# A change to a kernel

A Trainium2 kernel in raw Bass. Each change is traced through the code before it is run; then its result is given, and at the end why.

## The inputs

From the reference program:

~~~python
D_MODEL = 2048
BATCH = 1
SEQ = 512
DEPTH = 1
CHUNK = 64
N_PREV_CHUNKS = 8
BAND = N_PREV_CHUNKS + 1
REL_CLIP = 128
A_HEADS = 8
A_HEAD_DIM = 128
A_WIDTH = A_HEADS * A_HEAD_DIM
LRU_WIDTH = 512
LRU_BLOCKS = 8
LRU_BLOCK_DIM = LRU_WIDTH // LRU_BLOCKS
CONV_WIDTH = 4
LRU_C = 8.0
N_MEM = 256
C_HEADS = 4
C_HEAD_DIM = 128
C_WIDTH = C_HEADS * C_HEAD_DIM
MIX_WIDTH = A_WIDTH + LRU_WIDTH + C_WIDTH
IN_WIDTH = 3 * A_WIDTH + 2 * LRU_WIDTH + C_WIDTH
N_BRANCHES = 3
PEER_HEADS = 8
N_KEYS = 128
N_EXPERTS = N_KEYS * N_KEYS
PEER_QDIM = 256
PEER_HALF = PEER_QDIM // 2
PEER_TOPK = 16
TOK_BLOCK = 128
EPS = 1e-6
NEG = -1e30
kernel_name = "hybrid_chunk_attn_rglru_memxattn_peer"
~~~

The reference program's inputs, by name, type and shape:

~~~text
x: float32 [1, 512, 2048]
mem: float32 [1, 256, 2048]
norm1_g: float32 [2048]
w_in: float32 [2048, 4608]
attn_q_norm_g: float32 [128]
attn_k_norm_g: float32 [128]
rel_bias: float32 [8, 257]
conv_w: float32 [4, 512]
conv_b: float32 [512]
lru_wa: float32 [8, 64, 64]
lru_ba: float32 [512]
lru_wx: float32 [8, 64, 64]
lru_bx: float32 [512]
lru_lambda: float32 [512]
mem_norm_g: float32 [2048]
w_mem_kv: float32 [2048, 1024]
xq_norm_g: float32 [128]
xk_norm_g: float32 [128]
w_gate: float32 [2048, 6144]
b_gate: float32 [6144]
w_branch: float32 [2048, 2048]
w_o: float32 [2048, 2048]
norm2_g: float32 [2048]
w_peer_q: float32 [2048, 2048]
peer_keys: float32 [8, 2, 128, 128]
peer_u: float32 [16384, 2048]
peer_v: float32 [16384, 2048]
~~~

## The kernel

This version passes the check below. Parts that the changes do not touch are left out, as marked.

~~~python
from contextlib import ExitStack
import concourse.bass as bass
import numpy as np
from concourse import mybir
F32 = mybir.dt.float32
U32 = mybir.dt.uint32
F32R = mybir.dt.float32r
ALU = mybir.AluOpType
ACT = mybir.ActivationFunctionType
AX_X = mybir.AxisListType.X
P = 128
D = 2048
KC = D // P
S = 512
# ... lines 15 to 19 left out
HC = 4
# ... lines 21 to 90 left out
    before, behind, n = [[] for _ in range(NH)], [[] for _ in range(NH)], 2
# ... lines 92 to 101 left out
def parts_split(n, half=1):
    return n + 1 if isinstance(n, int) and n < R_V else 2 * n - R_V + half + 1
class Steps:
    def __init__(self, eng, sem):
        self.eng, self.sem, self.start, self.n, self.turn, self.per = eng, sem, 0, 0, None, 0
# ... lines 107 to 115 left out
    def wait(self, n=None):
        n = self.start + (self.n if n is None else n)
        self.eng.wait_ge(self.sem, n if self.turn is None else self.turn * self.per + n)
def hybrid_block(nc, x_t, mem_t, g1, g2, gmem, head_g, w_memk, w_memv, w_qk, w_lru_in, w_v, rel_rev,
                 lru_w, lru_vec, w_mix, b_gate, w_o, w_pq, keys, w_exp, u_rows, v_rows, out_t):
    ctx = ExitStack()
    with ctx:
        def sb(name, shape, dt=F32):
            return ctx.enter_context(nc.sbuf_tensor(name, shape, dt))
        def sem(name):
            return ctx.enter_context(nc.semaphore(name))
        ones = sb("ones", [P, P])
# ... lines 128 to 140 left out
        QM, KV, QC, GL, XL = 0, 4096, 12288, 14336, 16384
        MK, MV, TZ, Z = 18448, 19472, 20496, 22544
        base = -(-nc.sbuf_base // 64) * 64
        def place(name, kib, dims, dt=F32):
            return nc.alloc_sbuf_tensor_at(name, [P, *dims], dt, offset=base + int(kib * 1024))
# ... lines 146 to 148 left out
        arena = place("arena", 96, [Z + 4096])
# ... lines 150 to 185 left out
        x_idx = place("x_idx", 200.25, [NX])
        x_both = place("x_both", 202.875, [NX, 2], U32)
        x_w = place("x_w", 200.3125, [NX])
        x_dot = place("x_dot", 200.375, [NX])
        x_act = place("x_act", 200.4375, [NX])
        x_more = place("x_more", 202.8125, [NX])
        x_sel = place("x_sel", 202.75, [NX])
        ident_r = place("ident_r", 203, [P], F32R)
        def at(offset, *dims):
            n = int(np.prod(dims))
            v = arena[:, offset:offset + n]
            if len(dims) == 1:
                return v
            names = "abcd"[:len(dims)]
            return v.rearrange(f"p ({' '.join(names)}) -> p {' '.join(names)}", **dict(zip(names[1:], dims[1:])))
        memT = at(QM, KC, MEM)
        xsq = at(KV, KC, S)
        msq = at(QC, KC, MEM)
        qT = at(QM, HA, S)
        kT = at(KV, HA, S)
        vA = at(KV + 4096, TT, HA * DH)
        qkc = at(QC, HC, S)
        gl = at(GL, LC, S)
        xl = at(XL, LC, S + TAPS - 1)
        mk = at(MK, HC, MEM)
        mv = at(MV, MT, HC * DH)
        rt = [at(Z + 1024 * i, S) for i in range(2)]
        sq = [at(Z + 1024 * i + 512, S) for i in range(2)]
        lw = at(TZ, 2, LC, P)
        xc = at(KV + 4096, LC, S)
        rg = at(KV + 6144, LC, S)
# ... lines 217 to 222 stand in the diff
        s_sb = [at(Z + s_at[TT] * e, s_at[TT]) for e in range(2)]
        pT = [at(Z + 2 * s_at[TT] + (0, 512, 896, 1152)[kt], (TT - kt) * P) for kt in range(TT)]
        pTc = [at(Z + 2 * s_at[TT] + 512 * kt, S) for kt in range(MT)]
        qs = [at(XL + 512 * e, S) for e in range(2)]
        vs = [at(XL + 1024 + 512 * e, TT, DH) for e in range(2)]
        merged = at(KV, KC, S)
        sig = at(Z, 3, S)
        branches = [qT[:, k, :] for k in range(HA)] + [gl[:, k, :] for k in range(LC)] + [qkc[:, k, :] for k in range(HC)]
        branch_hi = [mix_hi[k // 12][:, k % 12, :] for k in range(KC)]
        branch_lo = [mix_lo[w][:, k, :] for w, n in enumerate((HA, LC, HC)) for k in range(n)]
        rtx = at(Z + 2048, S)
        sumsq = at(Z, S)
        sqx = at(Z + 512, S)
        rt2 = at(Z + 1024, S)
        h2 = [at(Z + 1536 + 512 * i, S) for i in range(2)]
        kys = at(QC, 2 * PH, NKEYS)
        qp = at(GL, SLOTS, S)
        sc = at(XL, SLOTS, TT, NKEYS)
        sv = at(MK, 2, 2, TT, TOPK)
        si = at(MK + 256, 2, 2, TT, TOPK).bitcast(U32)
        fpos = at(MK + 512, TT, TOPK).bitcast(U32)
        fa = at(MK + 576, TT * TOPK).bitcast(U32)
        fb = at(MK + 640, TT * TOPK).bitcast(U32)
        fv = at(MK + 704, TT, TOPK)
        ires = at(MK + 768, TT, TOPK)
        jres = at(MK + 832, TT, TOPK)
        cand = at(Z, TT, TOPK, TOPK)
        pick = at(Z + 1024, 2, TT * TOPK, TOPK)
        route = at(TZ, 3, TT, PH, TOPK)
        gmx = at(MV, TT * PH)
        gsum = at(MV + 32, TT * PH)
        grec = at(MV + 64, TT * PH)
        routeT = at(XL, 3, TM)
        bank = [ctx.enter_context(nc.psum_tensor(f"bank{i}", [P, S], F32)) for i in range(8)]
# ... lines 257 to 273 left out
        h_made, h_high = sem("h_made"), sem("h_high")
# ... lines 275 to 280 left out
        head_sq, head_ss, head_rt, head_ok = sem("head_sq"), sem("head_ss"), sem("head_rt"), sem("head_ok")
# ... lines 282 to 296 left out
                self.exped = sem(f"{n}_exped")
                self.probs = sem(f"{n}_probs")
                self.turned = sem(f"{n}_turned")
                self.probsT = sem(f"{n}_probsT")
                self.mixed = sem(f"{n}_mixed")
                self.out = sem(f"{n}_out")
        at_a, at_c = Attention("band"), Attention("cross")
        qc_sq, qc_ss, qc_rt, qc_ok = sem("qc_sq"), sem("qc_ss"), sem("qc_rt"), sem("qc_ok")
        gl_gelu, gl_ok = sem("gl_gelu"), sem("gl_ok")
        gate_ok, y_used, merged_ok = sem("gate_ok"), sem("y_used"), sem("merged_ok")
        x2_ok, x2_sq, x2_sum = sem("x2_ok"), sem("x2_sq"), sem("x2_sum")
        h2_ready = sem("h2_ready")
        h2_made, h2_hi = sem("h2_made"), sem("h2_hi")
        raw_in = [sem(f"raw_in{i}") for i in range(2)]
        split_hi, split_lo = sem("split_hi"), sem("split_lo")
        third_hi, third_lo, last_sq = sem("third_hi"), sem("third_lo"), sem("last_sq")
        keys_in, pq_copied, pq_scores, sc_copied, sc_free = (
            sem("keys_in"), sem("pq_copied"), sem("pq_scores"), sem("sc_copied"), sem("sc_free"))
        g_shift, g_exp, route_ok, route_tr, route_copied = (
            sem("g_shift"), sem("g_exp"), sem("route_ok"), sem("route_tr"), sem("route_copied"))
        ident_ok, tok_mm, tok_copied = sem("ident_ok"), sem("tok_mm"), sem("tok_copied")
        acc_zero, gath_col, gath_free, gath_gelu, gath_act = (
            sem("acc_zero"), sem("gath_col"), sem("gath_free"), sem("gath_gelu"), sem("gath_act"))
        x_ready, x_put, x_mm, x_copied, x_spread = (
            sem("x_ready"), sem("x_put"), sem("x_mm"), sem("x_copied"), sem("x_spread"))
        gath_in = [sem(f"gath_in{i}") for i in range(4)]
        tail_tr, tail_added = sem("tail_tr"), sem("tail_added")
        oh_i, oh_a, oh_b = sem("oh_i"), sem("oh_a"), sem("oh_b")
        tab_mm, tab_copied = sem("tab_mm"), sem("tab_copied")
        tab_out = [sem(f"tab_out{i}") for i in range(2)]
        gel_out = [sem(f"gel_out{i}") for i in range(2)]
# ... lines 328 to 334 stand in the diff
        def cross_s(e, q):
            return s_sb[e][:, MEM * q:MEM * (q + 1)]
        def head_place(t, k):
            return arena[:, bass.ds((4 * t + k) * S + (t // 4) * (QC - 2 * HA * S), S)]
        def landed(eng, tile):
            eng.wait_ge(slot_in[tile % SLOTS], 16 * (tile // SLOTS + 1))
        block = ctx.enter_context(nc.Block())
        @block.sync
        def _(sync):
            def load(tile, src):
                if tile >= SLOTS:
                    sync.wait_ge(tile_done, tile - SLOTS + 1)
                slot = ring[tile % SLOTS][:, :, :].rearrange("p a b -> p (a b)")
                sync.dma_start(slot, src).then_inc(slot_in[tile % SLOTS], 16)
            def row(w, n):
                return w[bass.ds(n, 1)].rearrange("a p n -> p (a n)")
            for q in range(4):
                sync.dma_start(memT[:, 4 * q:4 * q + 4, :], mem_t[:, 4 * q:4 * q + 4, :]).then_inc(mem_in[q], 16)
            load(0, w_memk[0])
            for q in range(4):
                sync.dma_start(xT[:, 4 * q:4 * q + 4, :], x_t[:, 4 * q:4 * q + 4, :]).then_inc(x_in[q], 16)
            for k in range(1, HC):
                load(T_MK + k, w_memk[k])
            for k in range(4):
                load(T_MV + k, w_memv[k])
            def load_half(slot, src):
                sync.dma_start(ring[slot][:, :, :].rearrange("p a b -> p (a b)"), src).then_inc(pair_in[slot], 16)
            for k in range(2):
                sync.wait_ge(tile_done, T_MV + k + 1)
                load_half(k, w_lru_in[k])
            def load_pairs(w, split, first, turns):
# ... lines 366 to 388 left out
            def load_tile(n, src, slot, number=None):
                sync.wait_ge(split_lo, n - 1 if number is None else number)
# ... lines 391 to 503 left out
        def _(pool):
            nc.gpsimd.memset(ident[:, :], 0.0).then_inc(pool_step, 1)
            pool.iota(iota[:, :], [[1, P]], base=0, channel_multiplier=0,
                      allow_small_or_imprecise_dtypes=True).then_inc(const_made, 1)
            pool.wait_ge(pool_step, 1)
            pool.affine_select(out=ident[:, :], in_=ident[:, :], compare_op=ALU.not_equal, fill=1.0, base=0,
# ... lines 510 to 512 left out
            def low_part(slot, number):
                for q in range(4):
                    part = slice(4 * q, 4 * q + 4)
                    pool.wait_ge(quarter_hi, 4 * number + q + 1)
                    nc.gpsimd.tensor_tensor(p_lo[:, part, :], ring[slot][:, part, :], p_hi[:, part, :].bitcast(F32),
                                            ALU.subtract).then_inc(quarter_lo, 1)
# ... lines 519 to 534 left out
            def fill_low(i):
# ... lines 536 to 538 left out
                nc.gpsimd.tensor_tensor(p_lo[:, part, :], ring[number % 2][:, part, :], p_hi[:, part, :].bitcast(F32),
                                        ALU.subtract).then_inc(quarter_lo, 1)
# ... lines 541 to 579 left out
                pool.wait_ge(x2_sum, c + 1)
                xk = xT[:, bass.ds(c, 1), :].rearrange("p a s -> p (a s)")
                nc.gpsimd.tensor_tensor(sqx, xk, xk, ALU.mult).then_inc(x2_sq, 1)
                pool.wait_ge(x2_sq, c + 1)
                nc.gpsimd.tensor_tensor(sumsq, sumsq, sqx, ALU.add).then_inc(x2_sum, 1)
            with pool.Fori(0, KC // 2 - 1) as t:
                for k in range(2):
                    low_part(1 - k, 2 * t + S_WO + 1 + k)
                    add_square(2 * t + k)
            low_part(1, S_WO + KC - 1)
            add_square(KC - 2)
            def low(n, b):
                pool.wait_ge(split_hi, n + 1)
                nc.gpsimd.tensor_tensor(w_lo[b][:, :, :], ring[b][:, :, :], w_hi[b][:, :, :].bitcast(F32),
                                        ALU.subtract).then_inc(split_lo, 1)
            pool.wait_ge(split_lo, 3)
            low(3, 1)
            with pool.Fori(2, R_DVE // 2) as t:
                for b in range(2):
                    low(2 * t + b, b)
            low(R_DVE - 1, (R_DVE - 1) % 2)
            pool.wait_ge(x_ready, 2)
            for k in range(NS):
                part, of = slice(NX * k, NX * k + NX), slice(NX * k, NX * k + NX)
                pool.dma_start(x_idx[part, :], x_of[P - NX:, of]).then_inc(x_put, 16)
                pool.dma_start(x_w[part, :], x_wof[P - NX:, of]).then_inc(x_put, 16)
            def column(index, i, b):
                nc.gpsimd.tensor_copy(g_col[b][:, :], index[:, bass.ds(i, 1), :].rearrange("p a h -> p (a h)")).then_inc(gath_col, 1)
            def gather(first, rows, index, t, following=None):
                for b in range(4):
                    pool.wait_ge(gath_col, 4 * t + b + 1 + first)
# ... lines 611 to 617 stand in the diff
                        column(index, 4 * t + b + 2, (b + 2) % 4)
                    else:
                        column(following, b - 2, b - 2)
            def gather_all(first, rows, index, count, following, begin=0):
                with pool.Fori(begin, count // 4 - 1) as t:
                    gather(first, rows, index, t)
                gather(first, rows, index, count // 4 - 1, following)
            pool.wait_ge(x_copied, 4)
            pool.dma_start(x_dram, x_h[0:NX, :]).then_inc(x_spread, 16)
            pool.wait_ge(x_put, 32 * NS)
            pool.wait_ge(x_spread, 16)
            pool.wait_ge(tab_out[1], 16 * (NTB // 2))
            pool.wait_ge(x_ready, 5)
            pool.wait_ge(gath_free, 1)
            for b in range(2):
                column(g_both, b, b)
            gather(0, half_rows[0], g_both, 0)
            for k in range(NS):
                pool.dma_start(x_tok[NX * k:NX * k + NX, :, :], x_dram.rearrange("p (a n) -> p a n", a=KC)
                               ).then_inc(x_spread, 16)
            gather_all(0, half_rows[0], g_both, PAIRS, x_both, 1)
            gather_all(PAIRS, half_rows[0], x_both, NX, g_both)
            gather_all(ROWS_U, half_rows[1], g_both, PAIRS, x_both)
            gather_all(ROWS_U + PAIRS, half_rows[1], x_both, NX, x_both)
        @block.scalar
        def _(act_e):
            def f(out, in_, func=ACT.Copy, **kw):
                return nc.scalar.activation(out, in_, func, **kw)
            for dst, src in ((vecs[:, 0:KC], g1), (vecs[:, KC:2 * KC], g2), (vecs[:, 2 * KC:], gmem),
                             (hgain[:, :], head_g), (bgate[:, :], b_gate), (lvec[:, :, :], lru_vec)):
                act_e.dma_start(dst, src).then_inc(vec_in, 16)
# ... lines 649 to 663 left out
            def head_root(n, width, number):
                act_e.wait_ge(head_ss, number)
                f(rt[n % 2][:, 0:width], bank[4 + n % 2][:, 0:width], ACT.Sqrt, scale=1.0 / DH,
                  bias=eps[:, 0:1]).then_inc(head_rt, 1)
            for k in range(HC):
                act_e.wait_ge(tile_done, T_MK + k + 1)
                f(mk[:, k, :], bank[k][:, 0:MEM]).then_inc(acc_copied, 1)
                if k >= 2:
                    act_e.wait_ge(head_ss, k - 1)
                f(sq[k % 2][:, 0:MEM], bank[k][:, 0:MEM], ACT.Square).then_inc(head_sq, 1)
# ... lines 674 to 684 left out
            for c in range(KC):
                act_e.wait_ge(h_made, c + 1)
                f(norm_hi[:, c, :], hT[:, c, :]).then_inc(h_high, 1)
            def high_part(slot, number, tiles, used, quarters=range(4)):
                act_e.wait_ge(pair_in[slot], 16 * tiles)
                for q in quarters:
                    if q < 3:
                        act_e.wait_ge(part_used, 3 * number + q - 2)
                    else:
                        act_e.wait_ge(tile_done, used)
                    part = slice(4 * q, 4 * q + 4)
                    f(p_hi[:, part, :], ring[slot][:, part, :]).then_inc(quarter_hi, 1)
# ... lines 697 to 700 left out
            act_e.wait_ge(tile_done, T_MV + 4)
            for m in range(MT):
                f(mv[:, m, :], bank[2 + m][:, :]).then_inc(v_copied, 1)
            high_part(1, 1, 1, T_LRU + 1)
            act_e.wait_ge(vec_in, 16 * 6)
            act_e.wait_ge(lam_abs, 1)
            f(sp[:, 1, :], sp[:, 0, :], ACT.Exp, scale=-1.0).then_inc(lam_exp, 1)
            def two_ahead(n, quarters=range(4)):
                high_part(n % 2, n + 2 - T_LRU, (n - T_LRU) // 2 + 2, n + 2, quarters)
            act_e.wait_ge(xl_zero, 1)
            for k in range(LC):
                act_e.wait_ge(tile_done, T_LRU + k + 1)
                f(xl[:, k, TAPS - 1:], bank[k][:, :]).then_inc(lin_copied, 1)
                two_ahead(T_LRU + k)
            act_e.wait_ge(h_ready, KC)
            def gate_pair(p):
                side = p // 2
                for k in (2 * (p % 2), 2 * (p % 2) + 1):
                    act_e.wait_ge(lru_mm, LC * side + k + 1)
                    if side and k == 0:
                        act_e.wait_ge(conv_ok, LC)
                    f((rg, ig)[side][:, k, :], bank[6 + k % 2][:, :], ACT.Sigmoid, bias=lvec[:, 5 + side, k:k + 1]
                      ).then_inc(lru_sig, 1)
                if side == 0:
                    act_e.wait_ge(sp_ok, 1)
                    for k in (2 * p, 2 * p + 1):
                        act_e.wait_ge(lru_sig, k + 1)
                        f(rg[:, k, :], rg[:, k, :], ACT.Tanh, scale=sp[:, 5, k:k + 1]).then_inc(lru_tanh, 1)
            for t in range(N_QK // 4):
                for k in range(4):
                    act_e.wait_ge(tile_done, 4 * t + T_QK + k + 1)
# ... lines 732 to 739 stand in the diff
                        gate_pair(k)
# ... lines 741 to 747 stand in the diff
            for half in range(2):
                for n in range(3):
                    two_ahead(T_V + 4 * half + n)
                act_e.wait_ge(tile_done, T_V + 4 * half + 4)
                for m in range(TT):
                    f(vA[:, m, 512 * half:512 * half + 512], bank[4 * half + m][:, :]).then_inc(v_copied, 1)
                if half == 0:
                    two_ahead(T_V + 3)
            def exps(h):
                e = h % 2
                for i in range(TT):
                    if h < HA:
                        q = ORDER[i]
                        act_e.wait_ge(at_a.shifted, TT * h + i + 1)
                        f(band_s(e, q), band_s(e, q), ACT.Exp, bias=nmax[:, e, q:q + 1],
                          accum_out=ssum[:, e, q:q + 1]).then_inc(at_a.exped, 1)
                    else:
                        act_e.wait_ge(at_c.shifted, TT * (h - HA) + (i + 1 if i < 2 else TT))
                        f(cross_s(e, i), cross_ps[i], ACT.Exp, bias=nmax[:, e, i:i + 1], scale=SCALE,
                          accum_out=ssum[:, e, i:i + 1]).then_inc(at_c.exped, 1)
            def copies(h):
                if h <= HA:
                    act_e.wait_ge(at_a.mixed, h)
                else:
                    act_e.wait_ge(at_c.mixed, h - HA)
                if h < HA:
                    for kt in range(TT):
                        act_e.wait_ge(at_a.turned, TT * h + (TT if kt else 1))
                        f(pT[kt], t_ps[kt]).then_inc(at_a.probsT, 1)
                else:
                    for kt in range(MT):
                        act_e.wait_ge(at_c.turned, MT * (h - HA) + (MT if kt else 1))
                        f(pTc[kt], bank[4 + kt][:, :]).then_inc(at_c.probsT, 1)
            def fill_high(i):
                number, k = S_QC + 1 + i // 4, i // 4
                high_part(number % 2, number, number // 2 + 1, T_LRU + number, (i % 4,))
# ... lines 784 to 808 left out
            def next_tile(c, b, quarters=range(4)):
                high_part((b + 1) % 2, 4 * c + S_MIX + b + 1, 2 * c + (S_MIX + b + 1) // 2 + 1, 4 * c + T_MIX + b + 1,
                          quarters)
# ... lines 812 to 832 left out
            with act_e.Fori(0, KC // 2 - 1) as t:
                for k in range(2):
                    high_part(1 - k, 2 * t + S_WO + 1 + k, t + (S_WO + 1 + k) // 2 + 1, 2 * t + T_WO + k + 1)
            high_part(1, S_WO + KC - 1, (S_WO + KC) // 2, T_WO + KC - 1)
# ... lines 837 to 933 left out
            def halves_ahead(n, b, j=None):
# ... lines 935 to 938 left out
                if j is not None:
# ... lines 940 to 970 left out
        def _(dve):
# ... lines 972 to 976 left out
            v.memset(ones[:, :], 1.0).then_inc(const_made, 1)
# ... lines 978 to 1011 left out
            for c in range(KC + 1):
# ... lines 1013 to 1015 left out
                if c:
                    dve.wait_ge(h_high, c)
                    v.tensor_tensor(norm_lo[:, c - 1, :], hT[:, c - 1, :], norm_hi[:, c - 1, :].bitcast(F32),
                                    ALU.subtract).then_inc(h_ready, 1)
# ... lines 1020 to 1027 left out
                step(v.tensor_tensor(s4, s4, z2, ALU.mult))
                step(v.tensor_scalar(s4, s4, 1.0 / odd, None, ALU.add))
            step(v.tensor_tensor(s4, s4, z, ALU.mult))
            step(v.tensor_scalar(s4, s4, 8.0, None, ALU.mult))
            step(v.tensor_scalar(z, lam, -4.0, 0.0, ALU.mult, ALU.max))
            v.tensor_tensor(sp[:, 5, :], s4, z, ALU.add).then_inc(sp_ok, 1)
            for k in range(LC):
                dve.wait_ge(lin_copied, k + 1)
                step(v.tensor_scalar(xc[:, k, :], xl[:, k, 0:S], lvec[:, 0, k:k + 1], lvec[:, 4, k:k + 1],
                                     ALU.mult, ALU.add))
                for tap in range(1, TAPS):
                    ins = v.scalar_tensor_tensor(out=xc[:, k, :], in0=xl[:, k, tap:tap + S], scalar=lvec[:, tap, k:k + 1],
                                                 in1=xc[:, k, :], op0=ALU.mult, op1=ALU.add)
                    if tap < TAPS - 1:
                        step(ins)
                    else:
                        ins.then_inc(conv_ok, 1)
            def lru_factors(k):
                t, decay = rg[:, k, :], la[:, k, :]
                dve.wait_ge(lru_tanh, k + 1)
                step(v.tensor_scalar(lr, t, 1.0, None, ALU.add))
                step(v.reciprocal(lr, lr))
                step(v.tensor_scalar(decay, t, -1.0, 1.0, ALU.mult, ALU.add))
                step(v.tensor_tensor(decay, decay, lr, ALU.mult))
                step(v.scalar_tensor_tensor(out=t, in0=t, scalar=4.0, in1=lr, op0=ALU.mult, op1=ALU.mult))
                step(v.tensor_tensor(t, t, lr, ALU.mult))
                v.tensor_scalar(t, t, 1e-12, 1.0, ALU.max, ALU.min).then_inc(lru_m2, 1)
            def lru_scan(k):
                u = ig[:, k, :]
                dve.wait_ge(lru_sig, LC + k + 1)
                step(v.tensor_tensor(u, u, xc[:, k, :], ALU.mult))
                dve.wait_ge(lru_mult, k + 1)
# ... lines 1060 to 1068 stand in the diff
                    if t == 2:
                        lru_scan(k)
            dve.wait_ge(bias_in, 16)
            v.memset(tb[0:CHUNK, :, 2 * P - CHUNK:], NEG).then_inc(bias_ok, 1)
            dve.wait_ge(bias_ok, 1)
            def shift(e, q, row, scale, done):
                step(v.reduce_max(smax[:, e, q:q + 1], row, AX_X))
                v.tensor_scalar(nmax[:, e, q:q + 1], smax[:, e, q:q + 1], scale, None, ALU.mult).then_inc(done, 1)
            def take(h):
                e = h % 2
                if h >= HA:
                    for q in range(TT):
                        dve.wait_ge(at_c.scores, TT * (h - HA) + (q + 1 if q < 2 else TT))
                        shift(e, q, cross_ps[q], -SCALE, at_c.shifted)
                    return
                if h >= 2:
                    dve.wait_ge(at_a.turned, TT * (h - 1))
                for i, q in enumerate(ORDER):
                    dve.wait_ge(at_a.scores, TT * h + max(i + 1, 2))
                    near = max(q - 1, 0) * P
                    w = (q + 1) * P
                    row = band_s(e, q)
                    if near:
                        st.did(v.tensor_scalar(row[:, 0:near], band_ps[q][:, 0:near], SCALE, tb[:, h, 0:1], ALU.mult, ALU.add))
                    v.scalar_tensor_tensor(out=row[:, near:w], in0=band_ps[q][:, near:w], scalar=SCALE,
                                           in1=tb[:, h, 2 * P - (w - near):], op0=ALU.mult, op1=ALU.add
                                           ).then_inc(at_a.taken, 1)
                    if near:
                        st.wait()
                    dve.wait_ge(at_a.taken, TT * h + i + 1)
                    shift(e, q, row, -1.0, at_a.shifted)
            def scale(h):
# ... lines 1101 to 1136 left out
            for k in range(KC):
# ... lines 1138 to 1141 left out
                v.tensor_tensor(branch_lo[k], branches[k], branch_hi[k].bitcast(F32), ALU.subtract).then_inc(branch_ready, 1)
# ... lines 1143 to 1152 left out
            def merged_low(c):
                dve.wait_ge(m_hi_ok, c + 1)
                v.tensor_tensor(h_lo[:, c, :], merged[:, c, :], h_hi[:, c, :].bitcast(F32), ALU.subtract
# ... lines 1156 to 1172 left out
            for k in range(4):
                if k == 3:
                    dve.wait_ge(split_hi, 1)
                    v.tensor_tensor(w_lo[1][:, :, :], ring[0][:, :, :], w_hi[1][:, :, :].bitcast(F32), ALU.subtract
                                    ).then_inc(split_lo, 1)
                add_x(KC // 4 - 1, k)
            dve.wait_ge(x2_ok, KC)
            v.tensor_tensor(h2[0], xT[:, KC - 1, :], xT[:, KC - 1, :], ALU.mult).then_inc(last_sq, 1)
            dve.wait_ge(split_hi, 2)
            v.tensor_tensor(w_lo[0][:, :, :], ring[1][:, :, :], w_hi[0][:, :, :].bitcast(F32), ALU.subtract
                            ).then_inc(split_lo, 1)
            dve.wait_ge(norm_rt, 3)
            step(v.reciprocal(rt2, rt2))
            for c in range(KC + 1):
                if c < KC:
                    if c >= 2:
                        dve.wait_ge(h2_ready, c - 1)
                    v.scalar_tensor_tensor(out=h2[c % 2], in0=xT[:, c, :], scalar=vecs[:, KC + c:KC + c + 1],
                                           in1=rt2, op0=ALU.mult, op1=ALU.mult).then_inc(h2_made, 1)
                if c:
                    dve.wait_ge(h2_hi, c)
                    v.tensor_tensor(h_lo[:, c - 1, :], h2[(c - 1) % 2], h_hi[:, c - 1, :].bitcast(F32), ALU.subtract
                                    ).then_inc(h2_ready, 1)
            dve.wait_ge(const_made, 4)
            for q in range(4):
                part = slice(4 * q, 4 * q + 4)
                if q < 3:
                    dve.wait_ge(third_hi, q + 1)
                else:
                    dve.wait_ge(split_hi, 3)
                v.tensor_tensor(w_lo[0][:, part, :], ring[0][:, part, :], w_hi[0][:, part, :].bitcast(F32), ALU.subtract
                                ).then_inc(third_lo if q < 3 else split_lo, 1)
            v.tensor_copy(ident_r[:, :], ident[:, :]).then_inc(ident_ok, 1)
            dve.sem_inc(sc_free, 4)
# ... lines 1207 to 1214 stand in the diff
                    pause()
                    for s, val, idx in groups:
                        st.did(v.max_index(idx[:, half], val[:, half], s))
                    pause()
                    if half.start == 0:
                        for s, val, idx in groups:
                            st.did(v.match_replace(s, val[:, half], s, LOWEST))
                        pause()
            with dve.Fori(0, PH // 2) as t:
                st.loop(t, 2 * (15 * TT + 10))
                for e in range(2):
                    for side in range(2):
                        k = 2 * e + side
                        dve.wait_ge(sc_copied, 4 * t + k + 1)
                        best16([(sc[:, k, m, :], sv[:, e, side, m, :], si[:, e, side, m, :]) for m in range(TT)])
                        dve.sem_inc(sc_free, 1)
                    step(v.tensor_tensor(cand, sv[:, e, 0, :, :].unsqueeze(3).to_broadcast([P, TT, TOPK, TOPK]),
                                         sv[:, e, 1, :, :].unsqueeze(2).to_broadcast([P, TT, TOPK, TOPK]), ALU.add))
                    best16([(cand[:, m, :, :].rearrange("p a b -> p (a b)"), fv[:, m, :], fpos[:, m, :]) for m in range(TT)])
                    st.did(v.tensor_tensor(route[:, 2, :, bass.ds(2 * t + e, 1), :].rearrange("p m a k -> p m (a k)"),
                                           fv, fv, ALU.max))
                    pos = fpos.rearrange("p a b -> p (a b)")
                    st.did(v.tensor_scalar(fa, pos, 4, None, ALU.logical_shift_right))
                    step(v.tensor_scalar(fb, pos, TOPK - 1, None, ALU.bitwise_and))
                    for side, which in ((0, fa), (1, fb)):
                        st.did(v.tensor_tensor(pick[:, side, :, :], which.unsqueeze(2).to_broadcast([P, TT * TOPK, TOPK]),
                                               iota[:, 0:TOPK].unsqueeze(1).to_broadcast([P, TT * TOPK, TOPK]), ALU.is_equal))
                    st.wait()
                    for side in range(2):
                        pk = pick[:, side, :, :].rearrange("p (m k) n -> p m k n", m=TT)
                        st.did(v.tensor_tensor(pk, pk, si[:, e, side, :, :].unsqueeze(2).to_broadcast([P, TT, TOPK, TOPK]), ALU.mult))
# ... lines 1246 to 1253 left out
            v.tensor_tensor(gv, gv, gmx.unsqueeze(2).to_broadcast([P, TT * PH, TOPK]), ALU.subtract).then_inc(g_shift, 1)
# ... lines 1255 to 1269 left out
            dve.sem_inc(x_ready, 1)
# ... lines 1271 to 1274 left out
            def low(b, number):
                dve.wait_ge(split_hi, number)
                v.tensor_tensor(w_lo[b][:, :, :], ring[b][:, :, :], w_hi[b][:, :, :].bitcast(F32), ALU.subtract
# ... lines 1278 to 1307 left out
            dve.sem_inc(y_added, KC)
            dve.sem_inc(gath_free, 4)
            def low_half(b, n, half):
                part = slice(half * (KC // 2), (half + 1) * (KC // 2))
                dve.wait_ge(split_hi, parts_split(n, half))
                v.tensor_tensor(w_lo[b][:, part, :], ring[b][:, part, :], w_hi[b][:, part, :].bitcast(F32), ALU.subtract
                                ).then_inc(split_lo, 1)
            def weigh(g, a, j):
# ... lines 1316 to 1323 left out
                v.tensor_tensor(act_lo[a][:, j, 0:ND], raw, act_hi[a][:, j, 0:ND].bitcast(F32), ALU.subtract).then_inc(act_ok, 1)
# ... lines 1325 to 1465 left out
        def _(pe):
            def mm(out, lhsT, rhs, start=True, stop=True):
                return nc.tensor.matmul(out, lhsT, rhs, start=start, stop=stop)
            def project(n, out, rhs):
                landed(pe, n)
                for k in range(KC):
                    ins = mm(out, ring[n % SLOTS][:, k, :], rhs(k), start=(k == 0), stop=(k == KC - 1))
                ins.then_inc(tile_done, 1)
            def head_sum(n, width, number):
                pe.wait_ge(head_sq, number)
                mm(bank[4 + n % 2][:, 0:width], ones[:, :], sq[n % 2][:, 0:width]).then_inc(head_ss, 1)
            pe.wait_ge(const_made, 4)
            pe.wait_ge(mem_acc, 3)
            for c in range(4):
                ins = mm(bank[6][:, 0:MEM], ones[:, :], msq[:, c, :], start=(c == 0), stop=(c == 3))
            ins.then_inc(norm_ss, 1)
            landed(pe, T_MK)
            for c in range(KC):
                pe.wait_ge(mem_h, c + 1)
                ins = mm(bank[0][:, 0:MEM], ring[0][:, c, :], memT[:, c, :], start=(c == 0), stop=(c == KC - 1))
            ins.then_inc(tile_done, 1)
            for k in range(HC):
                if k:
                    project(T_MK + k, bank[k][:, 0:MEM], lambda c: memT[:, c, :])
                if k:
                    if k >= 3:
                        pe.wait_ge(head_rt, k - 2)
                    head_sum(k - 1, MEM, k)
                if k == 1:
                    pe.wait_ge(x_acc, 3)
                    pe.wait_ge(norm_rt, 1)
                    for c in range(4):
                        ins = mm(bank[6][:, :], ones[:, :], xsq[:, c, :], start=(c == 0), stop=(c == 3))
                    ins.then_inc(norm_ss, 1)
            pe.wait_ge(head_rt, HC - 2)
            head_sum(HC - 1, MEM, HC)
            pe.wait_ge(acc_copied, HC)
            pe.wait_ge(head_sq, HC)
            for n in range(4):
                landed(pe, T_MV + n)
                w = ring[n][:, :, :].rearrange("p (c a) b -> p c (a b)", c=4)
                for c in range(4):
                    for m in range(MT):
                        ins = mm(bank[2 + m][:, :], memT[:, 4 * n + c, m * P:(m + 1) * P], w[:, c, :],
                                 start=(n == 0 and c == 0), stop=(n == 3 and c == 3))
                ins.then_inc(tile_done, 1)
            def split_mm(out, wh, wl, rh, rl, start, stop):
                mm(out, wh, rh, start=start, stop=False)
                mm(out, wh, rl, start=False, stop=False)
                return mm(out, wl, rh, start=False, stop=stop)
            def project_split(number, out, r_hi, r_lo, between=None):
                for q in range(4):
                    pe.wait_ge(quarter_lo, 4 * number + q + 1)
# ... lines 1519 to 1525 stand in the diff
            def lru_gates(p):
                side = p // 2
                pe.wait_ge(lw_in, 64)
                for k in (2 * (p % 2), 2 * (p % 2) + 1):
                    pe.wait_ge(conv_ok, k + 1)
                    if p:
                        pe.wait_ge(lru_sig, 2 * p + k % 2 - 1)
                    mm(bank[6 + k % 2][:, :], lw[:, side, k, :], xc[:, k, :]).then_inc(lru_mm, 1)
            for k in range(LC):
                if k == 2:
                    pe.wait_ge(v_copied, MT)
# ... lines 1537 to 1543 stand in the diff
                    lru_gates(4 * t + k - 1)
            for t in range(2):
                for k in range(4):
                    if t == 0:
                        pe.wait_ge(lin_copied, k + 1)
                    else:
                        pe.wait_ge(head_sq, HC + k + 1)
                    project_split(4 * t + S_QK + k, bank[k][:, :], norm_hi, norm_lo,
                                  (lambda: with_gates(t, k)) if 4 * t + k <= 4 else lambda: last_head(t, k))
            with pe.Fori(2, N_QK // 4) as t:
                for k in range(4):
                    pe.wait_ge(head_sq, 4 * t + HC + k - 3)
                    project_split(4 * t + S_QK + k, bank[k][:, :], norm_hi, norm_lo, lambda: last_head(t, k))
            for half in range(2):
                if half:
                    pe.wait_ge(head_rt, HC + N_QK)
                for n in range(4):
                    wh, wl = (w[:, :, :].rearrange("p (c a) b -> p c (a b)", c=4) for w in (p_hi, p_lo))
                    for c in range(4):
                        pe.wait_ge(quarter_lo, 4 * (S_V + 4 * half + n) + c + 1)
                        for m in range(TT):
                            if half == 0 and n == 0 and c == 0:
                                pe.wait_ge(head_sq, HC + N_QK - TT + m + 1)
                            tok = slice(m * P, (m + 1) * P)
# ... lines 1568 to 1574 stand in the diff
                    pe.wait_ge(at_a.staged_q, h + 1)
                    pe.wait_ge(at_a.taken, TT * h)
                    for q in ORDER:
                        mm(band_ps[q], qs[h % 2][:, q * P:(q + 1) * P], kT[:, h, 0:(q + 1) * P]).then_inc(at_a.scores, 1)
                else:
                    j = h - HA
                    pe.wait_ge(at_c.staged_q, j + 1)
                    pe.wait_ge(at_a.taken, TT * HA)
                    pe.wait_ge(at_c.exped, TT * j)
                    for q in range(TT):
                        mm(cross_ps[q], qs[h % 2][:, q * P:(q + 1) * P], mk[:, j, :]).then_inc(at_c.scores, 1)
            def turn(h):
                e = h % 2
                if h <= HA:
                    pe.wait_ge(at_a.probsT, TT * h)
                    pe.wait_ge(at_a.out, h)
                else:
                    pe.wait_ge(at_c.probsT, MT * (h - HA))
                    pe.wait_ge(at_c.out, h - HA)
                for i in range(TT):
                    if h < HA:
                        q = ORDER[i]
                        pe.wait_ge(at_a.probs, TT * h + i + 1)
                        for kt in range(q + 1):
                            ins = nc.tensor.transpose(t_ps[kt][:, (q - kt) * P:(q - kt + 1) * P],
                                                      band_s(e, q)[:, kt * P:(kt + 1) * P], ident[:, :])
                            if i == TT - 1:
                                ins.then_inc(at_a.turned, 1)
                    else:
                        pe.wait_ge(at_c.probs, TT * (h - HA) + i + 1)
                        for kt in range(MT):
                            ins = nc.tensor.transpose(bank[4 + kt][:, i * P:(i + 1) * P],
# ... lines 1607 to 1609 left out
            def mix_head(h):
                e = h % 2
                if h < HA:
                    pe.wait_ge(at_a.staged_v, h + 1)
                    for kt in range(TT):
                        pe.wait_ge(at_a.probsT, TT * h + kt + 1)
                        ins = mm(bank[4][:, kt * P:], vs[e][:, kt, :], pT[kt], start=(kt == 0), stop=(kt == TT - 1))
                    ins.then_inc(at_a.mixed, 1)
                else:
                    j = h - HA
                    pe.wait_ge(at_c.staged_v, j + 1)
                    for kt in range(MT):
                        pe.wait_ge(at_c.probsT, MT * j + kt + 1)
                        ins = mm(bank[4][:, :], vs[e][:, kt, :], pTc[kt], start=(kt == 0), stop=(kt == MT - 1))
                    ins.then_inc(at_c.mixed, 1)
            def fill(i):
# ... lines 1626 to 1635 left out
                if q == 1 and 1 <= k <= HC:
                    pe.wait_ge(qc_sq, k)
                    mm(fill_ps[(k - 1) % 2], ones[:, :], fill_sq[(k - 1) % 2][:, :]).then_inc(qc_ss, 1)
# ... lines 1639 to 1683 left out
            mm(bank[6][:, :], ones[:, :], sumsq, start=True, stop=False)
            pe.wait_ge(last_sq, 1)
            mm(bank[6][:, :], ones[:, :], h2[0], start=False, stop=True).then_inc(norm_ss, 1)
            pe.wait_ge(keys_in, 16)
            def scores(n, k):
                pe.wait_ge(pq_copied, n + 1)
                for m in range(TT):
                    ins = mm(bank[4 + k][:, m * P:(m + 1) * P], qp[:, k, m * P:(m + 1) * P],
# ... lines 1692 to 1708 left out
            def u_tile(e, n, b, out, first=False, between=None):
# ... lines 1710 to 1712 left out
                for part in range(4):
                    ins = u_quarter(b, out, part)
                    if part == 1 and between is not None:
                        between()
# ... lines 1717 to 1749 left out
            for j in range(JG):
                n = R_U1 + j
                u_tile(n - E_R, n, n % 2, bank[BANK_U[n % 2]][:, 0:ND])
                if j == TOK_AFTER:
                    pe.wait_ge(ident_ok, 1)
                    pe.wait_ge(sc_copied, 2 * PH)
                    for c in range(KC):
                        dst = bank[4 + c // 4][:, (c % 4) * P:(c % 4 + 1) * P]
                        mm(dst, h_hi[:, c, TM:], ident_r[:, :], start=True, stop=False)
                        ins = mm(dst, h_lo[:, c, TM:], ident_r[:, :], start=False, stop=True)
# ... lines 1760 to 1769 left out
            def tables(t, b, first, parts=4):
                n = 2 * t + b + R_TAB
                for q in range(4):
# ... lines 1773 to 1776 left out
                    for half in range(2 if q < parts else 0):
                        if not (first and b == 0 and q < 2):
                            pe.wait_ge(tab_copied, 2 * k + half - 3)
                        for i in range(4):
                            at_row = 4 * half + i
                            ins = mm(bank[4 + 2 * (q % 2) + half][:, i * P:(i + 1) * P], ohA[q % 2][:, at_row, :],
# ... lines 1783 to 1796 left out
            def x_tokens():
                pe.wait_ge(tab_copied, TAB_PARTS)
                for c in range(KC):
                    dst = bank[4 + c // 4][0:NX, (c % 4) * P:(c % 4 + 1) * P]
                    mm(dst, h_hi[:, c, ND:TM], ident_r[:, :], start=True, stop=False)
                    ins = mm(dst, h_lo[:, c, ND:TM], ident_r[:, :], start=False, stop=True)
# ... lines 1803 to 1840 left out
            for c in range(KC):
                ins = mm(bank[4][:, NX * c:NX * c + NX], x_acc2[:, c, :], x_sel[:, :])
# ... lines 1843 to 1893 left out
~~~

## The check

Each version is built for the chip and then run in the instruction-level simulator with its race detector on. The run must end, and the outputs must be finite and agree with the reference within bounds. A version can fail by a data race, a semaphore race, a deadlock, NaN or inf, wrong values, a read of memory that it has not written, or a refusal by the build. The simulator fills memory that was never written with NaN and refuses most reads of bytes that still belong to an earlier tile.

## Change 1, to the kernel above

~~~diff
--- before.py
+++ after.py
@@ -217,6 +217,11 @@
         ig = at(XL, LC, S)
         la = at(Z + 2048, LC, S)
         lr = at(TZ + 1536, S)
+        sq_hi = [nc.alloc_sbuf_tensor_at(f"sq_hi{i}", [P, S], F32R, offset=base + 96 * 1024 + 4 * (QC + 512 * i))
+                 for i in range(2)]
+        sq_lo = [nc.alloc_sbuf_tensor_at(f"sq_lo{i}", [P, S], F32R, offset=base + 96 * 1024 + 4 * (Z + 1024 * i + 512))
+                 for i in range(2)]
+        ones_r = place("ones_r", 203.0625, [P], F32R)
         fill_sq = [place(f"fill_sq{i}", 199.0625 + 2 * i, [S]) for i in range(2)]
         tb = at(TZ, HA, 2 * P)
         s_at = [P * q * (q + 1) // 2 for q in range(TT + 1)]
@@ -328,7 +333,7 @@
         wg_in, act_raw = [sem(f"wg_in{i}") for i in range(2)], [sem(f"act_raw{i}") for i in range(2)]
         u_gelu, act_part, act_ok, y_added = sem("u_gelu"), sem("act_part"), sem("act_ok"), sem("y_added")
         out_done = sem("out_done")
-        wait_held, pool_held = sem("wait_held"), sem("pool_held")
+        held, head_lo = sem("held"), sem("head_lo")
         dve_step, pool_step = sem("dve_step"), sem("pool_step")
         def band_s(e, q):
             return s_sb[e][:, s_at[q]:s_at[q + 1]]
@@ -611,7 +616,7 @@
                     for half in range(2):
                         to = 2 * (b % 2) + half
                         pool.wait_ge(gath_free, 8 * t + 2 * b + half + 1 + 2 * first)
-                        pool.sem_inc(pool_held, 1)
+                        pool.sem_inc(held, 1)
                         pool.indirect_dma_start(grow[to][:, :], None, rows,
                                                 bass.IndirectOffsetOnAxis(g_col[b][:, half:half + 1], 0)).then_inc(gath_in[to], 16)
                     if following is None or b < 2:
@@ -732,8 +737,10 @@
                     f(head_place(t, k), bank[k][:, :]).then_inc(acc_copied, 1)
                     act_e.wait_ge(head_ss, 4 * t + k + HC - 1)
                     f(sq[k % 2], bank[k][:, :], ACT.Square).then_inc(head_sq, 1)
+                    act_e.wait_ge(head_sq, 4 * t + k + HC + 1)
+                    f(sq_hi[k % 2][:, :], sq[k % 2]).then_inc(h_high, 1)
                     ahead = (k % 2, 4 * t + S_QK + k + 2, 2 * t + S_QK // 2 + k // 2 + 2, 4 * t + T_QK + k + 2)
-                    high_part(*ahead, quarters=(0,))
+                    high_part(*ahead, quarters=(0, 1, 2))
                     act_e.wait_ge(head_ok, 4 * t + k + HC - 1)
                     head_root(k, S, 4 * t + k + HC + 1)
                     if t == 0:
@@ -741,7 +748,7 @@
                     if t == 2:
                         act_e.wait_ge(lru_m2, k + 1)
                         f(rg[:, k, :], rg[:, k, :], ACT.Sqrt).then_inc(lru_mult, 1)
-                    high_part(*ahead, quarters=(1, 2, 3))
+                    high_part(*ahead, quarters=(3,))
             act_e.wait_ge(lru_ok, LC)
             act_e.wait_ge(rel_out, 16)
             act_e.dma_start(tb, bass.AP(rel_dram, P - 1, [[HA * EXT - 1, P], [EXT, HA], [1, 2 * P]])).then_inc(bias_in, 16)
@@ -1060,9 +1067,13 @@
                 step(v.tensor_tensor(u, u, rg[:, k, :], ALU.mult))
                 v.tensor_tensor_scan(out=gl[:, k, :], data0=la[:, k, :], data1=u, initial=0.0, op0=ALU.mult, op1=ALU.add
                                      ).then_inc(lru_ok, 1)
+            v.tensor_copy(ones_r[:, :], ones[:, :]).then_inc(head_lo, 1)
             dve.wait_ge(conv_ok, LC)
             for t in range(N_QK // 4):
                 for k in range(4):
+                    dve.wait_ge(h_high, KC + 4 * t + k + 1)
+                    v.tensor_tensor(sq_lo[k % 2][:, :], sq[k % 2], sq_hi[k % 2][:, :].bitcast(F32), ALU.subtract
+                                    ).then_inc(head_lo, 1)
                     head_norm(k, head_place(t, k), S, hgain[:, t // 2:t // 2 + 1], 4 * t + k + HC + 1)
                     if t == 1:
                         lru_factors(k)
@@ -1207,8 +1218,8 @@
             def best16(groups):
                 def pause():
                     st.wait()
-                    dve.sem_inc(wait_held, 1)
-                dve.sem_inc(wait_held, 1)
+                    dve.sem_inc(held, 1)
+                dve.sem_inc(held, 1)
                 for half in (slice(0, 8), slice(8, 16)):
                     for s, val, idx in groups:
                         st.did(v.max(val[:, half], s))
@@ -1519,7 +1530,7 @@
                     for c in range(4 * q, 4 * q + 4):
                         ins = split_mm(out, p_hi[:, c, :], p_lo[:, c, :], r_hi[:, c, :], r_lo[:, c, :], c == 0, c == KC - 1)
                     ins.then_inc(part_used if q < 3 else tile_done, 1)
-                    if q == 0 and between is not None:
+                    if q == 2 and between is not None:
                         between()
             pe.wait_ge(h_ready, KC)
             pe.wait_ge(head_rt, HC)
@@ -1537,7 +1548,10 @@
                 project_split(k, bank[k][:, :], norm_hi, norm_lo)
             def last_head(t, k):
                 pe.wait_ge(head_rt, 4 * t + k + HC - 2)
-                head_sum((k - 1) % 4, S, 4 * t + k + HC)
+                n = (k - 1) % 2
+                pe.wait_ge(head_lo, 4 * t + k + 1)
+                mm(bank[4 + n][:, :], ones_r[:, :], sq_hi[n][:, :], start=True, stop=False)
+                mm(bank[4 + n][:, :], ones_r[:, :], sq_lo[n][:, :], start=False, stop=True).then_inc(head_ss, 1)
             def with_gates(t, k):
                 if t or k:
                     last_head(t, k)
@@ -1568,7 +1582,7 @@
                             ins = split_mm(bank[4 * half + m][:, :], norm_hi[:, 4 * n + c, tok], norm_lo[:, 4 * n + c, tok],
                                            wh[:, c, :], wl[:, c, :], n == 0 and c == 0, n == 3 and c == 3)
                         ins.then_inc(part_used if c < 3 else tile_done, 1)
-                        if half == 0 and n == 0 and c == 0:
+                        if half == 0 and n == 0 and c == 2:
                             last_head(N_QK // 4, 0)
             def head_scores(h):
                 if h < HA:
~~~

### Trace

1. The diff, hunk by hunk.
 - 217: new `sq_hi[i]` at arena words QC+512i, `sq_lo[i]` at Z+1024i+512, and `ones_r` at 203.0625 KiB, all F32R.
 - 328: `wait_held` and `pool_held` go; `held` and `head_lo` come.
 - 611 and 1207: Pool and DVE both increment `held`.
 - 732 and 741: ACT writes `sq_hi` and increments `h_high`; quarters 0 to 2 of the tile ahead move before `head_root`, with only quarter 3 after it.
 - 1060: DVE copies `ones_r`, then writes `sq_lo` per head, incrementing `head_lo`.
 - 1519: `between` runs after q == 2.
 - 1537: `last_head` does two F32R matmuls into bank 4+n.
 - 1568: the last head's sum moves to c == 2.

2. Addresses. `sq[i]` is `at(Z + 1024 * i + 512, S)`, so `sq_lo[i]` lies exactly on it and DVE subtracts in place at equal offsets. `sq_hi` covers words 12288 to 13311. `msq` (12288 to 16383) held those words; its last reads feed `norm_ss`, long before ACT's QK loop, which follows `tile_done` from later PE work. `head_place` with t = 0 to 3 covers words 0 to 8191, `vA` and `rg` end at 12288, and `gl` starts at 14336. `qkc` shares QC, but its heads are projected in the later fill, as `qc_ss` in `fill` shows. Nothing printed uses those words during the QK phase.

3. `ones_r` occupies 203.0625 to 203.5625 KiB. `fill_sq[1]` occupies 201.0625 to 203.0625, so they touch without overlapping. `ident_r` at 203 to 203.5 does overlap. Is a live value lost? `ident_r` is written by DVE only after the h2 loop, and `ones_r` is last read by head 15's sum; DVE has by then waited for `head_rt` of head 15. The lifetimes are disjoint. `ones_r` ends 64 bytes past `ident_r`. The Trainium skill's SBUF page gives about 208 KiB usable; `base` depends on omitted lines, so the exact total cannot be formed, and any growth is tiny.

4. Does `ones` exist before the copy? DVE's own `v.memset(ones...)` increments `const_made`. PE waits for `const_made` 4 before its first sums, and DVE's later work depends on those sums through PE and ACT. The copy is therefore ordered after it by more than queue order.

5. Counts, with head n = 4t+k.
 - `h_high` gets 16 from `norm_hi`, then one per head, all from ACT. DVE's wait 16+n+1 is head n's `sq_hi`.
 - `head_lo` is 1 from `ones_r`, then n+2 after head n. `last_head` for tile n waits n+1, which is head n-1. At n = 1 it waits 2 (copy and head 0); at n = 8 it waits 9 (head 7); at the end 17 (head 15).
 - ACT's `head_sq` wait is HC+n+1, its own Square of head n.
 - `(k - 1) % 2` at k = 0 gives 1, matching heads 3, 7, 11 and 15.

6. Reuse of the pairs. Before Square of head n, ACT waits `head_ss` n+3. Four counts come from the memory heads, so n+3 is head n-2's second matmul. The first matmul has no increment, but the TensorE page says matmuls complete in program order. Both buffers of that parity have been read, and DVE's subtraction preceded that sum through `head_lo`. Square and the `sq_hi` write are safe. For n = 0 the wait of 3 covers memory head 2, the earlier user of `sq[0]`; for n = 1 it is 4, memory head 3.

7. Bank 4+n. The wait `head_rt` 4t+k+HC-2 = n+2 in tile n means head n-3's root has read the same bank. The two matmuls are adjacent, start then accumulate, with no other group in that bank between them. Both operands are F32R and were written under F32R names by ACT or DVE, so types match. `sq_hi` plus `sq_lo` restores the square closely and ones are exact, so precision holds.

8. Does the new ACT order deadlock? In iteration n ACT fills quarters 0 to 2 of tile n+2, waiting `part_used` 3*number+q-2, which is PE's use of that quarter of tile n+1. Only then does it run `head_root(n)`, needing head n's sum. PE does that sum in tile n+1 after q == 2, whose `part_used` increment comes before `between()`. PE's quarters 0 to 2 of tile n+1 were filled by ACT in iteration n-1, and quarter 3 after `head_root(n-1)` there. PE's sum needs `head_rt` of head n-2 and `head_lo` of head n. DVE reaches that subtraction after `head_norm(n-1)`, whose root ACT ran in iteration n-1. No cycle arises.

9. Quarter 3 waits `tile_done` of n+1, after that tile's `between`. For tile p+1, `lru_gates(p)` needs `lru_sig` from earlier pairs: p = 1 waits 1 and 2 from `gate_pair(0)`, run in ACT's iteration 0. ACT's `gate_pair(n)` comes before quarter 3 and needs the gates in `between`, after q == 2, which quarter 3 of tile n+2 does not hold up. At t = 2, `lru_m2` comes from DVE's t = 1 factors, and `lru_mult` releases `lru_scan` before quarter 3. These close.

10. Last trip, n = 15. ACT fills quarters 0 to 2 of V tile 1, waiting for quarters of V tile 0. PE's c = 0 there waits `head_sq` up to 20, which is head 15's Square, issued before those fills. After c = 2 increments `part_used`, `last_head(4, 0)` supplies head 15's sum; ACT roots it and quarter 3 follows tile 0. Had the call stayed beyond c == 2, `tile_done` would still not block it. This matches.

11. `held`: Pool and DVE increment it, and no printed line waits on it. The two renamed semaphores give two back, so the total is unchanged and no wait can be met by the wrong increment.

12. `project_split` has possible callers with `between` in omitted lines of the mix phase; the lines are not available, and printed callers outside QK pass none.

13. The riskiest new access is the `sq_hi`/`sq_lo` reuse. It is closed by `act_e.wait_ge(head_ss, 4 * t + k + HC - 1)`, and the reordering is closed by `between()` following the q == 2 increment. The forecast is a pass; the residual risk is in omitted callers and the space limit.

Verdict before the run: it passes the check (chance of passing: 85 in 100).

### Result

The version passed the check. It also gave the right result on a Trainium2 chip.

## Why change 1 passed

A near version failed with a data race:

~~~text
RaceCondition: Single-core race (core 0)
WRITE(arena_55) without proper synchronization with prior op WRITE(sq_hi0_120) which is Activation instruction #160, but this WRITE is only synchronized with Activation instructions through #156.
Prior Instruction I-2475 : ACT Activation wait:S[head_sq]>=13 out=[dt.float32r@sq_hi0_120_set:[[512, 128], [1, 512]]] in=[dt.float32@arena_55_set+23056:[[26640, 128], [1, 512]], 0, 1, 0] func=ActivationFunctionType.Copy  update:S[h_high]++1
[cut]
~~~

From that version to this one:

~~~diff
--- before.py
+++ after.py
@@ -218,5 +218,6 @@
         la = at(Z + 2048, LC, S)
         lr = at(TZ + 1536, S)
-        sq_hi = [place(f"sq_hi{i}", 199.0625 + 2 * i, [S], F32R) for i in range(2)]
+        sq_hi = [nc.alloc_sbuf_tensor_at(f"sq_hi{i}", [P, S], F32R, offset=base + 96 * 1024 + 4 * (QC + 512 * i))
+                 for i in range(2)]
         sq_lo = [nc.alloc_sbuf_tensor_at(f"sq_lo{i}", [P, S], F32R, offset=base + 96 * 1024 + 4 * (Z + 1024 * i + 512))
                  for i in range(2)]
~~~

The easiest place to break was the address of `sq_hi`. The arena holds Z + 4096 = 26640 words, so it runs from 96 to 200.0625 KiB. The near version put `sq_hi[0]` at 199.0625 KiB, arena word 26384, so it shared 256 words with `la[:, 3, :]` (words 26128 to 26639).

The message's ACT instruction waits `head_sq` 13 and reads arena word 23056, so it is head 8's `f(sq_hi[k % 2][:, :], sq[k % 2])`. The arena write is likely DVE's `decay` in `lru_factors(3)`, run after `head_norm` of head 7. Before head 8's square, ACT waits `head_ss` 11, which covers head 6; no printed wait makes it stay behind those factors. Both engines could write the shared words, and `lru_scan(3)` reads `la` only later.

The passing line's `offset=base + 96 * 1024 + 4 * (QC + 512 * i)` moves the pair to words 12288 to 13311. `msq` there is finished, `rg` ends at 12288 and `gl` starts at 14336. Reuse of the pair is ordered by `act_e.wait_ge(head_ss, 4 * t + k + HC - 1)`. The deciding rule, that overlapping writes by two engines need synchronization between them, comes from the message and the skill's overview page.

The trace in hindsight. The forecast was right. Step 2 decided it: it placed `sq_hi` in words 12288 to 13311 and found the neighbours idle. Step 13 ranked pair reuse as the riskiest access; that is ordered, but the near version shows placement was the sharper risk.

Step 10, "Had the call stayed beyond c == 2": false, the removed line had the call at `c == 0`. Step 1, "quarters 0 to 2 of the tile ahead move before `head_root`": quarter 0 was already before it in the removed line `high_part(*ahead, quarters=(0,))`; only quarters 1 and 2 move. The counts recomputed in steps 5 to 10 agree with the code.

Step 3's claim that DVE waited for head 15's root rests on left-out lines of `head_norm`. Step 12 and the space total in step 3 were left open; the build and the run settle both for this version.

To carry over. When a new buffer is placed by a raw offset, convert its range to the words of every array it may alias, the arena's tail included, and check that the lifetimes are disjoint and that the other engine's accesses there are ordered.
